# A change to a kernel

A Trainium2 kernel in raw Bass. Each change is traced through the code before it is run; then its result is given, and at the end why.

## The inputs

From the reference program:

~~~python
D_MODEL = 1024
BATCH = 1
SEQ = 1024
DEPTH = 2
GRID_W = 64
CTX_LEN = 256
ROPE_THETA = 10000.0
Q_BLOCK = 128
EPS = 1e-6
HALF_WIDTH = D_MODEL // 2
A_HEAD_DIM = 64
A_HEADS = HALF_WIDTH // A_HEAD_DIM
A_KV_HEADS = 2
A_WIDTH = A_HEADS * A_HEAD_DIM
A_KV_WIDTH = A_KV_HEADS * A_HEAD_DIM
B_HEAD_DIM = 128
B_HEADS = HALF_WIDTH // B_HEAD_DIM
B_WIDTH = B_HEADS * B_HEAD_DIM
B_CONV = 3
B_CHUNK = 128
IN_EVEN = A_WIDTH + 2 * A_KV_WIDTH + 4 * B_WIDTH + 4 * B_HEADS
MIX_EVEN = A_WIDTH + B_WIDTH
C_HEAD_DIM = 64
C_V_DIM = 2 * C_HEAD_DIM
C_HEADS = HALF_WIDTH // C_V_DIM
C_WIDTH = C_HEADS * C_V_DIM
D_HEADS = 4
D_Q_LORA = 256
D_KV_LORA = 128
D_NOPE = 64
D_ROPE = 32
D_V_DIM = HALF_WIDTH // D_HEADS
D_WIDTH = D_HEADS * D_V_DIM
IN_ODD = 3 * C_WIDTH + D_Q_LORA + D_KV_LORA + D_ROPE
MIX_ODD = C_WIDTH + D_WIDTH
N_EXPERTS = 32
N_GROUPS = 4
TOP_K = 2
D_EXPERT = 512
MOE_BLOCK = 128
kernel_name = "hybrid_gqa_mlstm_diffattn_mla_moe_prefix_dit"
~~~

The reference program's inputs, by name, type and shape:

~~~text
x: float32 [1, 1024, 1024]
c: float32 [1, 1024]
ctx: float32 [1, 256, 1024]
c_ctx: float32 [1024]
w_ada: float32 [2, 1024, 6144]
b_ada: float32 [2, 6144]
g_mix: float32 [2, 1024]
g_ffn: float32 [2, 1024]
e_w_in: float32 [1, 1024, 2832]
e_w_out: float32 [1, 1024, 1024]
e_g_q: float32 [1, 64]
e_g_k: float32 [1, 64]
e_conv_w: float32 [1, 3, 1024]
e_conv_b: float32 [1, 1024]
e_b_gates: float32 [1, 16]
e_g_h: float32 [1, 512]
o_w_in: float32 [1, 1024, 1952]
o_w_out: float32 [1, 1024, 1024]
o_g_qc: float32 [1, 64]
o_g_kc: float32 [1, 64]
o_lam: float32 [1, 4, 64]
o_g_sub: float32 [1, 128]
o_g_cq: float32 [1, 256]
o_w_uq: float32 [1, 256, 384]
o_g_ckv: float32 [1, 128]
o_w_ukv: float32 [1, 128, 768]
o_g_qd: float32 [1, 96]
o_g_kd: float32 [1, 96]
w_router: float32 [1024, 32]
b_router: float32 [32]
w1: float32 [2, 32, 1024, 512]
w3: float32 [2, 32, 1024, 512]
w2: float32 [2, 32, 512, 1024]
~~~

## The kernel

This version passes the check below. Parts that the changes do not touch are left out, as marked.

~~~python
import math
from contextlib import ExitStack
import numpy as np
import concourse.bass as bass
from concourse import mybir
F32 = mybir.dt.float32
I32 = mybir.dt.int32
U32 = mybir.dt.uint32
F32R = mybir.dt.float32r
ALU = mybir.AluOpType
ACT = mybir.ActivationFunctionType
AX = mybir.AxisListType
P = 128
D = 1024
KD = D // P
SEQ, CTX = 1024, 256
T = SEQ + CTX
NT, NTC = T // P, CTX // P
# ... lines 19 to 23 left out
BH, BD = 4, 128
# ... lines 25 to 52 left out
    def up(self, k=1):
        self.k += k
        return self.sem, k
# ... lines 56 to 70 left out
    def own():
        dve.wait_ge(*c.now())
# ... lines 73 to 92 left out
COLS_A = 96
# ... lines 94 to 96 left out
NCHUNK = 2 * 6 * D // 512
EARLY = 2 * D // 512
LAST = range(NCHUNK - 8, NCHUNK)
# ... lines 100 to 109 left out
        mm = pe.matmul(ps[:, (at + m) * 2:(at + m) * 2 + 2], row[:, m * P:(m + 1) * P], L.pick[:, :], start=True, stop=True)
    mm.then_inc(done, 1)
def ada_load(eng, A, q, dst, done):
    layer, col = q // (NCHUNK // 2), q % (NCHUNK // 2) * 512
# ... lines 114 to 123 left out
def modulation(nc, g, A, L):
    with nc.cleanup_on_exit():
        last = nc.alloc_sbuf_tensor("wa_last", [P, KD * 512], F32)
        zT, qT = (ap[:, :, :].rearrange("p a t -> p (a t)") for ap in (L.zT, L.qT))
        wa = [ap.rearrange("p (k n) -> p k n", k=KD) for ap in (zT[:, 0:KD * 512], zT[:, KD * 512:2 * KD * 512], qT[:, 0:KD * 512], last[:, :])]
# ... lines 129 to 142 left out
        with nc.Block() as block:
            @block.sync
            def _(sp):
                sp.dma_start(rows_a[:, :], A["b_ada"].rearrange("l (a p) -> (l a) p", p=P)).then_inc(vec_in, 16)
                for at, name, pat in ((COL_C, "c", "a (k p) -> (a k) p"), (COL_CC, "c_ctx", "(k p) -> k p"),
                                      (COL_GMIX, "g_mix", "a (k p) -> (a k) p"), (COL_GFFN, "g_ffn", "a (k p) -> (a k) p"),
                                      (COL_CW, "e_conv_w", "a w (k p) -> (a w k) p"), (COL_CB, "e_conv_b", "a (k p) -> (a k) p")):
                    src = A[name].rearrange(pat, p=P)
# ... lines 151 to 163 left out
            def _(pe):
                pe.wait_ge(const_in, 16)
                pe.wait_ge(vec_in, 16 * 7)
                pe.transpose(ps_cols[:, 0:COLS_A], rows_a[:, :], g.ident[0:COLS_A, 0:COLS_A])
                pe.transpose(ps_cols[:, 128:128 + COLS_B], rows_b[:, :], g.ident[0:COLS_B, 0:COLS_B]).then_inc(turned, 1)
                pe.wait_ge(silu_done, 1)
                pe.wait_ge(picked, 1)
                def turn(q):
                    pe.wait_ge(row_out, q + 1)
                    ada_turn(pe, L, ps_mt, 4 * q, mrow[:, q % 2, :], mod_turned)
                for q in range(EARLY):
                    pe.wait_ge(w_in[q], 16)
                    if q >= 2:
                        pe.wait_ge(row_out, q - 1)
                    ada_product(pe, L, ps_mod[:, q % 2, :], wa[q], mod_mm)
                    if q:
                        turn(q - 1)
                turn(EARLY - 1)
            @block.scalar
            def _(act):
                act.wait_ge(c.sem, 3)
                act.activation(th[:, :], g.cols[:, 0:2 * KD], ACT.Tanh, scale=0.5).then_inc(tanh_done, 1)
                for q in range(EARLY):
                    act.wait_ge(mod_mm, q + 1)
                    if q >= 2:
                        act.wait_ge(mod_turned, q - 1)
                    act.copy(mrow[:, q % 2, :], ps_mod[:, q % 2, :]).then_inc(row_out, 1)
                    if q == 1:
                        for h in range(2):
                            act.wait_ge(L.x_in[h], 16)
                            act.activation(ps_sq[:, h, :], L.x[:, h, :], ACT.Square, accum_out=L.xs[:, h, 0:1]).then_inc(x_sq, 1)
# ... lines 195 to 238 left out
    for first, second, op, at in ((cos, sin, ALU.subtract, 0), (sin, cos, ALU.add, 1)):
# ... lines 240 to 261 left out
def modulation_of(g, layer, i, h, k):
    kind = 1 if isinstance(i, int) and i == 0 else 0
    return g.gain[:, layer, 0, k:k + 1, kind], g.mod[:, layer * 48 + V_SH1 * KD + k:layer * 48 + V_SH1 * KD + k + 1, kind]
def even_project(nc, g, A, L):
    QK = AW + AKW
    Z0, V0 = W_Z, W_V
    with nc.cleanup_on_exit():
        w, x = L.w, L.x
        hT = nc.alloc_sbuf_tensor("hT", [P, 2, KD, P], F32)
        S = Shared()
        qk = nc.alloc_sbuf_tensor("qk", [P, QK], F32)
        S.sq = nc.alloc_sbuf_tensor("sq", [P, QK], F32)
        S.nrm = nc.alloc_sbuf_tensor("nrm", [P, QK], F32)
        qkr = S.sq
        S.ra = nc.alloc_sbuf_tensor("ra", [P, AH + AKV, AD // 2], F32)
        S.rb = nc.alloc_sbuf_tensor("rb", [P, AH + AKV, AD // 2], F32)
        vo = nc.alloc_sbuf_tensor("vo", [P, 2 * BW], F32)
        S.ss = nc.alloc_sbuf_tensor("hn_ss", [P, 16], F32)
        S.r = nc.alloc_sbuf_tensor("hn_r", [P, 16], F32)
        S.s1 = nc.alloc_sbuf_tensor("hn_s1", [P, 16], F32)
        S.s2 = nc.alloc_sbuf_tensor("hn_s2", [P, 16], F32)
# ... lines 283 to 286 left out
        def s(name):
            return nc.alloc_semaphore("ep_" + name)
# ... lines 289 to 299 left out
            def _(sp):
                with sp.Fori(0, PAIRS - 1) as j:
                    for h in range(2):
                        sp.wait_ge(t_done, j * 4 + 2 * h + 2)
                        sp.dma_start(x[:, h, :], A["x"][0, bass.ds(j * 256 + h * P, P), :]).then_inc(x_in[h], 16)
            @block.gpsimd
            def _(pool):
                pool.memset(zeros[:, :], 0.0).then_inc(zeroed, 1)
                pool.wait_ge(zeroed, 1)
                pool.wait_ge(L.w_in[2], 16)
                rows = g.y_dram.rearrange("(b p) d -> p b d", p=P)
                for half in range(2):
                    pool.dma_start(rows[:, :, half * 512:(half + 1) * 512],
                                   zeros[:, :].unsqueeze(1).to_broadcast([P, YB, 512])).then_inc(filled, 16)
                pool.wait_ge(filled, 32)
# ... lines 315 to 486 left out
def even_mlstm(nc, g, A, L):
    NC = 64
    def s(name):
        return nc.alloc_semaphore("ml_" + name)
    with nc.cleanup_on_exit():
# ... lines 492 to 503 left out
        row_dram = nc.dram_tensor("ml_rows", (2, 2, NC, P), F32, kind="Internal").ap()
        staging = nc.alloc_sbuf_tensor("ml_staging", [P, 4, 4, BH, P], F32)
        qs, ks, qa, tm = (staging[:, :, n, :, :] for n in range(4))
        LATE = LAST[0] - EARLY
        VV, HW = 4 * BH * (P + 4), 2 * BH * P
# ... lines 509 to 511 left out
        wa = [staging[:, 2 * n:2 * n + 2, :, :, :].rearrange("p a b h t -> p (a b h t)").rearrange("p (k n) -> p k n", n=512) for n in range(2)]
# ... lines 513 to 522 left out
        ps_c = nc.alloc_psum_tensor("ml_ps_c", [P, 2, 512], F32)
# ... lines 524 to 528 left out
        ada_in = [s(f"ada_in{b}") for b in range(len(wa))]
        ada_mm, ada_row, ada_turned, ada_done = s("ada_mm"), s("ada_row"), s("ada_turned"), s("ada_done")
# ... lines 531 to 538 left out
        def sums(d, h):
# ... lines 540 to 551 left out
        with nc.Block() as block:
            @block.sync
            def _(sp):
# ... lines 555 to 567 left out
                def rows_in(b, step):
                    d, row = b % 2, step * 4 + 4 * (b // 2)
                    for n in range(2):
                        src = row_dram[n, d:d + 1, bass.ds(row, BH), :].rearrange("d r t -> d (r t)")
# ... lines 572 to 694 left out
            def _(act):
                act.sem_inc(w_ready, 4)
                act.sem_inc(kg_ready, 2)
                def ada_out(n):
                    act.wait_ge(ada_mm, n + 1)
                    if n >= 2:
                        act.wait_ge(ada_turned, n - 1)
                    act.copy(mrow[:, n % 2, :], ps_c[:, n % 2, :]).then_inc(ada_row, 1)
                def middle(cc):
                    if cc > 2:
                        act.wait_ge(z_out, cc - 2)
                    act.activation(yb[cc % 3], L.zT[:, cc, :], ACT.Identity, scale=halfw[:, cc + 8:cc + 9], bias=halfw[:, cc + 24:cc + 25]).then_inc(mid_out, 1)
                def gate(cc):
# ... lines 708 to 710 left out
                    act.activation(tb[cc % 2], yb[cc % 3], ACT.Tanh, scale=BD ** 0.5 if cc < 4 else 1.0).then_inc(t_out, 1)
# ... lines 712 to 715 left out
                act.activation(a_col, bcum, ACT.Exp, scale=-1.0).then_inc(gate_exp, 1)
                act.wait_ge(gate_exp, 1)
                act.activation(g_col, a_col, ACT.Ln, bias=g.ones[:, 0:1]).then_inc(gate_ln, 1)
# ... lines 719 to 723 left out
                act.activation(ai_row, mx_row, ACT.Exp, scale=-1.0, bias=m_col[:, 1:2]).then_inc(ga, 1)
                act.activation(g_row, a_row, ACT.Exp, bias=m_col[:, 2:3]).then_inc(ga, 1)
                act.wait_ge(gd, 7)
                act.activation(em_col, em_col, ACT.Exp, scale=-1.0).then_inc(ga, 1)
# ... lines 728 to 739 left out
                act.wait_ge(ada_turned, LATE)
# ... lines 741 to 755 left out
            def _(dve):
                def own():
                    dve.wait_ge(*c.now())
                taps = lambda ap, a: ap.rearrange("p (w k) -> p w k", k=8)[:, :, a:a + 4]
                for a, scale in ((0, 0.5 * BD ** -0.5), (4, 0.5)):
                    dve.tensor_scalar(taps(halfw[:, :], a), taps(g.cols[:, COL_CW:COL_CW + 32], a), scale, None, ALU.mult).then_inc(taps_in, 1)
# ... lines 762 to 764 left out
                def convolve(cc):
# ... lines 766 to 775 left out
                    dve.sem_inc(conv_out, 1)
# ... lines 777 to 809 left out
                dve.sem_inc(gd, 1)
# ... lines 811 to 819 left out
                dve.sem_inc(gd, 1)
# ... lines 821 to 830 left out
                dve.sem_inc(tabs_ready, 1)
# ... lines 832 to 835 left out
                dve.sem_inc(sw_ready, 2)
                dve.sem_inc(n_done, 2)
                dve.sem_inc(h_out, 2)
                dve.sem_inc(c_out, 4)
                dve.wait_ge(ada_turned, LATE)
                dve.tensor_tensor(g.mod[:, 4 * EARLY:4 * (EARLY + LATE), :], ps_n[:, 0, 0:8 * LATE].rearrange("p (a w) -> p a w", w=2),
                                  L.ba[:, 4 * EARLY:4 * (EARLY + LATE)].unsqueeze(2).to_broadcast([P, 4 * LATE, 2]), ALU.add).then_inc(ada_done, 1)
# ... lines 843 to 885 left out
def even_attend(nc, g, A, L):
# ... lines 887 to 897 left out
    for n, (t, j) in enumerate(pairs):
        first_chunk.append(k)
        k += len(chunks_of(t))
        groups = ntiles(t) // 2
        for i in range(max(groups, FIRST) + 1):
# ... lines 903 to 906 left out
            if i < groups:
# ... lines 908 to 914 left out
        done_groups.append(group_of[n, groups - 1] + 1)
# ... lines 916 to 920 left out
    def s(name):
        return nc.alloc_semaphore("ea_" + name)
    with nc.cleanup_on_exit():
        sx0 = nc.alloc_sbuf_tensor("ea_sx", [P, AKV, T], F32)
        sx = [L.zT[:, 4 + 2 * i:6 + 2 * i, :] for i in range(2)] + [sx0[:, :, :]]
        pT = nc.alloc_sbuf_tensor("ea_pT", [P, 2, NT, AKV, NJ * P], F32)
        mins = nc.alloc_sbuf_tensor("ea_mins", [P, 3, AKV, 4], F32)
# ... lines 928 to 933 stand in the diff
        c = Count(nc, "ea_dve_step")
# ... lines 935 to 940 stand in the diff
        def key_tiles(t, j):
# ... lines 942 to 947 stand in the diff
                    t, j = pairs[n]
                    a, b = chunks_of(t)[ci]
# ... lines 950 to 952 left out
                    for kv in range(AKV):
                        rows = slice(AD * kv, AD * kv + AD)
                        pe.matmul(ps_s[:, k % 2, kv, 0:b - a], L.qT[rows, j, t * P:(t + 1) * P], L.kT[rows, a:b],
                                  start=True, stop=True).then_inc(s_done, 1)
                def turn(n, i):
# ... lines 958 to 963 left out
                    for m in range(4):
                        kt, kv = 2 * i + m // 2, m % 2
                        mm = pe.transpose(ps_t[:, group % BANKS, m * P:(m + 1) * P], sx[n % 3][:, kv, kt * P:(kt + 1) * P], g.ident)
                    mm.then_inc(t_done, 1)
                def spread(t):
# ... lines 969 to 971 left out
                    for j in range(NJ):
                        for kv in range(AKV):
                            mm = pe.matmul(ps_t[AD * kv:AD * kv + AD, group % BANKS, j * P:(j + 1) * P],
                                           inv[:, t % 2, kv * NJ + j:kv * NJ + j + 1].to_broadcast([P, AD]), g.ident, start=True, stop=True)
# ... lines 976 to 991 left out
                for n, (t, j) in enumerate(pairs):
                    nc_ = len(chunks_of(pairs[n + 2][0])) if n + 2 < len(pairs) else 0
                    groups = ntiles(t) // 2
# ... lines 995 to 1011 left out
            def _(act):
                def exps(n):
# ... lines 1014 to 1017 left out
                    for kv in range(AKV):
                        act.wait_ge(m_ready, 2 * n + kv + 1)
                        act.activation(sx[n % 3][:, kv, 0:keys], sx[n % 3][:, kv, 0:keys], ACT.Exp, scale=-1.0,
                                       bias=mins[:, n % 3, kv, 3:4], accum_out=sums[:, t % 2, kv * NJ + j:kv * NJ + j + 1]).then_inc(e_done, 1)
# ... lines 1022 to 1031 left out
                def spread_out(t):
# ... lines 1033 to 1035 left out
                    act.copy(rb[:, t % 2, :], ps_t[:, r_group[t] % BANKS, :]).then_inc(t_act, 1)
# ... lines 1037 to 1049 left out
            def _(dve):
                def own():
                    dve.wait_ge(*c.now())
# ... lines 1053 to 1075 left out
                def inverse(t):
# ... lines 1077 to 1079 left out
                    dve.reciprocal(inv[:, t % 2, :], sums[:, t % 2, :]).then_inc(inv_ready, 1)
# ... lines 1081 to 1102 left out
def broadcast_rows(pe, g, ps, col, done):
    for k in range(KD):
        mm = pe.matmul(ps[:, k * P:(k + 1) * P], col[:, k:k + 1].to_broadcast([P, P]), g.ident, start=True, stop=True)
    mm.then_inc(done, 1)
def mix_out(nc, g, A, layer, M, R):
    tag = f"mo{layer}_"
    HW = 512
    def s(name):
        return nc.alloc_semaphore(tag + name)
    tiles = [(tile0 + j, kind) for count, tile0, kind in M.sections for j in range(2 * count)]
    N = len(tiles)
    kinds = []
    for _, kind in tiles:
        if kind not in kinds:
            kinds.append(kind)
    NROW = 3 * len(kinds)
    NH = 1 if M.turned else 2
    with nc.cleanup_on_exit():
# ... lines 1121 to 1127 left out
        sq = nc.alloc_sbuf_tensor(tag + "sq", [P, 4, HW], F32)
        nh = N * M.heads
        ss, rs, s1, s2 = (nc.alloc_sbuf_tensor(tag + n, [P, nh], F32) for n in ("ss", "rs", "s1", "s2"))
# ... lines 1131 to 1137 stand in the diff
        ps_r = nc.alloc_psum_tensor(tag + "ps_r", [P, 512], F32)
        ps_l = nc.alloc_psum_tensor(tag + "ps_l", [P, 512], F32)
        c = Count(nc, tag + "dve_step")
        pc = Count(nc, tag + "pool_step")
# ... lines 1142 to 1144 left out
        x_in, x_st = [s(f"x_in{b}") for b in range(4)], [s(f"x_st{b}") for b in range(4)]
        f_st = [s("f_st0"), s("f_st1")]
        stats, normed = s("stats"), s("normed")
# ... lines 1148 to 1155 stand in the diff
            @block.sync
            def _(sp):
                if M.gate is not None:
                    sp.dma_start(M.gate[:, 0:2, :], M.gate_rows[:, 0:2, :]).then_inc(gate_in[0], 16)
                for n in range(4):
                    if M.turned and n < 2:
                        for h in range(2):
                            at = h * HW // 2 + 2 * n * HALF
# ... lines 1164 to 1167 left out
                for n in range(4):
                    sp.dma_start(x[:, n, :], M.x_from(tiles[n][0])).then_inc(x_in[n], 16)
# ... lines 1170 to 1187 stand in the diff
                    sp.dma_start(R.f_dram[tile * P:(tile + 1) * P, :], f[:, n % 2, :]).then_inc(f_st[n % 2], 16)
# ... lines 1189 to 1196 stand in the diff
                    sp.wait_ge(x_st[b], 16 * len(range(b, N, 4)))
                for b in range(2):
                    sp.wait_ge(f_st[b], 16 * len(range(b, N, 2)))
            @block.gpsimd
            def _(pool):
                def own():
                    pool.wait_ge(*pc.now())
                for n, (tile, kind) in enumerate(tiles):
                    pool.wait_ge(stats, 1 + sum(n >= a for a, _ in groups[1:]))
# ... lines 1206 to 1208 left out
                    pool.tensor_tensor(r3, r3, rs[:, n * M.heads:(n + 1) * M.heads].unsqueeze(2).to_broadcast([P, M.heads, HW // M.heads]), ALU.mult).then_inc(*pc.up())
                    own()
                    last = pool.tensor_tensor(r3, r3, M.gain, ALU.mult)
                    if M.gate is not None:
                        last.then_inc(*pc.up())
                        pool.wait_ge(gate_in[n >= 2], 16)
                        pool.tensor_scalar(M.gate[:, n, :], M.gate[:, n, :], 0.5, 0.5, ALU.mult, ALU.add).then_inc(*pc.up())
# ... lines 1216 to 1229 stand in the diff
                for kind in kinds:
                    for col in (g.mod[:, layer * 48 + V_G1 * KD:layer * 48 + V_G1 * KD + KD, kind],
                                g.gain[:, layer, 1, :, kind],
                                g.mod[:, layer * 48 + V_SH2 * KD:layer * 48 + V_SH2 * KD + KD, kind]):
                        if n > 1:
                            pe.wait_ge(row_out, n - 1)
                        broadcast_rows(pe, g, ps_row[n % 2], col, row_mm)
                        n += 1
                def cat(n):
                    tile = tiles[n][0]
                    pe.wait_ge(normed, n + 1)
# ... lines 1241 to 1244 left out
                    for half in range(2 - NH, 2):
                        for k in range(4):
                            mm = pe.transpose(ps_c[:, half, k * P:(k + 1) * P], M.halves[half](tile)[:, k * P:(k + 1) * P], g.ident)
# ... lines 1248 to 1261 left out
                def turn_f(n):
# ... lines 1263 to 1265 left out
                    for half in range(2):
                        for k in range(4 * half, 4 * half + 4):
                            mm = pe.transpose(ps_f[:, half, (k % 4) * P:(k % 4) * P + P], f[:, n % 2, k * P:(k + 1) * P], g.ident)
# ... lines 1269 to 1279 left out
                    mm.then_inc(r_done, 1)
                def fold(n):
                    pe.wait_ge(parts_out, n + 1)
# ... lines 1283 to 1291 stand in the diff
                        turn_f(n - 1)
                    if n + 1 < N:
# ... lines 1294 to 1305 stand in the diff
                fold(N - 1)
            @block.scalar
            def _(act):
                for n in range(NROW):
                    act.wait_ge(row_mm, n + 1)
                    act.copy(rows[:, n, :], ps_row[n % 2]).then_inc(row_out, 1)
                def cat_out(n):
                    if n > 1:
                        act.wait_ge(o_done, n - 1)
                    for half in range(2 - NH, 2):
                        act.wait_ge(c_done, NH * n + half + NH - 1)
                        act.copy(cT[:, n % 2, 4 * half:4 * half + 4, :], ps_c[:, half, :].rearrange("p (k t) -> p k t", t=P)).then_inc(c_act, 1)
                def f_out(n):
                    if n:
                        act.wait_ge(r_done, n)
                    for half in range(2):
                        act.wait_ge(f_done, 2 * n + half + 1)
                        act.copy(fT[:, 4 * half:4 * half + 4, :], ps_f[:, half, :].rearrange("p (k t) -> p k t", t=P)).then_inc(f_act, 1)
# ... lines 1324 to 1326 left out
                def parts_of(n):
# ... lines 1328 to 1330 left out
                    act.copy(parts[:, :], ps_r[:, 0:P]).then_inc(parts_out, 1)
                def logits(n):
# ... lines 1333 to 1335 left out
                    act.activation(lg[:, n % 2, :], ps_l[:, 0:NE], ACT.Tanh, scale=0.5).then_inc(lg_ready, 1)
                cat_out(0)
                for n in range(N):
# ... lines 1339 to 1341 left out
                        cat_out(n + 1)
                    squares(n)
                    if n > 1:
# ... lines 1345 to 1356 stand in the diff
                logits(N - 1)
            @block.vector
            def _(dve):
                def own():
                    dve.wait_ge(*c.now())
                hd = HW // M.heads
                for a, b in groups:
                    own()
                    part, at = M.rows[:, tiles[a][0]:tiles[b - 1][0] + 1, :], slice(a * M.heads, b * M.heads)
                    dve.tensor_tensor(sq[:, 0:b - a, :], part, part, ALU.mult).then_inc(*c.up())
                    own()
                    dve.tensor_reduce(ss[:, at].rearrange("p (t n) -> p t n", t=b - a), sq[:, 0:b - a, :].rearrange("p t (n d) -> p t n d", d=hd),
# ... lines 1369 to 1373 left out
                    dve.sem_inc(stats, 1)
# ... lines 1375 to 1377 left out
                for n, (tile, kind) in enumerate(tiles):
                    base, h = 3 * kinds.index(kind), n % 2
# ... lines 1380 to 1393 left out
                    dve.scalar_tensor_tensor(out=f[:, h, :], in0=x[:, n % 4, :], scalar=xs[:, h, 2:3], in1=rows[:, base + 1, :],
                                             op0=ALU.mult, op1=ALU.mult).then_inc(*c.up())
                    own()
                    dve.tensor_tensor(f[:, h, :], f[:, h, :], rows[:, base + 2, :], ALU.add).then_inc(f_ready, 1)
# ... lines 1398 to 1406 stand in the diff
                                             op0=ALU.add, op1=ALU.mult).then_inc(*c.up())
                scores(N - 2)
                scores(N - 1)
def even_mix(g, A, L):
    M = Shared()
    M.sections = [(1, 0, 1), (NTL // 2, NTC, 0)]
    M.w_out = A["e_w_out"][0]
    M.x_rows = lambda t: g.x_dram[t * P:(t + 1) * P, :]
    M.x_from = lambda t: A["ctx"][0, t * P:(t + 1) * P, :] if t < NTC else A["x"][0, (t - NTC) * P:(t - NTC + 1) * P, :]
    M.heads, M.rows = BH, L.hb[:, :, :]
    M.gain = g.bc["e_g_h"].rearrange("p (n d) -> p n d", d=BD)
    M.gate = L.qT[:, :, :].rearrange("p a t -> p (a t)").rearrange("p (n d) -> p n d", d=BW)
    M.gate_rows = g.vo_dram[:, BW:2 * BW].rearrange("(t p) n -> p t n", p=P)
    M.room = L.zT[:, 4:8, :].rearrange("p a t -> p (a t)")
    M.turned = lambda t, k: L.catT[:, k, t * P:(t + 1) * P]
    M.halves = (None, lambda t: L.hb[:, t, :])
    M.early, M.late = 0, LAST
# ... lines 1424 to 1435 left out
def odd_front(nc, g, A, L, R):
# ... lines 1437 to 1442 left out
    def s(name):
        return nc.alloc_semaphore("of_" + name)
    with nc.cleanup_on_exit():
# ... lines 1446 to 1456 left out
        zT = nc.alloc_sbuf_tensor("of_zT", [P, 3, P], F32)
# ... lines 1458 to 1466 left out
        bank = {"q": 0, "k": 1, "v": 2, "l": 3}
# ... lines 1468 to 1478 left out
        with nc.Block() as block:
            @block.sync
            def _(sp):
# ... lines 1482 to 1491 left out
                for name, (at, width) in GO.items():
                    src = A[name].rearrange("a b d -> a (b d)") if name == "o_lam" else A[name]
                    sp.dma_start(L.go[:, at:at + width], src.partition_broadcast(P)).then_inc(g_in, 16)
# ... lines 1495 to 1511 left out
            def _(pool):
                for n in range(NT):
                    if n:
                        pool.wait_ge(t_done, n)
                        pool.wait_ge(x_sq, n)
                    for k in range(2):
                        pool.indirect_dma_start(out=y[:, k, :], out_offset=None, in_=R.y_dram,
                                                in_offset=bass.IndirectOffsetOnAxis(R.dest[:, 2 * n + k:2 * n + k + 1].bitcast(U32), 0)).then_inc(y_in, 16)
                pool.wait_ge(y_in, 32 * NT)
# ... lines 1521 to 1575 left out
                def up(n):
                    pe.wait_ge(zt_out, n + 1)
                    pe.wait_ge(out["l"], n + 1)
                    pe.wait_ge(out["k"], n + 1)
                    if n:
                        pe.wait_ge(lt_out, n)
                    else:
                        pe.wait_ge(up_in, 16)
                        pe.wait_ge(w_in["uq"], 16)
                    if lat(n):
                        for k in range(2):
                            pe.matmul(ps_r[:, bank["l"], 0:QW], zT[:, k, :], wuq[:, k, :], start=k == 0, stop=k == 1)
                    for half, ps in enumerate((ps_r[:, bank["k"], 0:KV], ps_x[:, 0, 0:KV])):
                        mm = pe.matmul(ps, zT[:, 2, :], wukv[:, half * KV:(half + 1) * KV], start=True, stop=True)
                    mm.then_inc(u_done, 1)
# ... lines 1591 to 1608 left out
            def _(act):
                act.wait_ge(row_mm, 1)
                act.copy(ctx_row, ps_a[:, :, :]).then_inc(row_out, 1)
                def scale_y(n):
                    act.wait_ge(y_in, 32 * (n + 1))
                    act.activation(y[:, 0, :], y[:, 0, :], ACT.Copy, scale=R.gate[:, n, 0:1]).then_inc(y_scaled, 1)
# ... lines 1615 to 1617 left out
                def modulate(n):
# ... lines 1619 to 1621 left out
                    kind = 0 if lat(n) else 1
                    for k in range(KD if n else KD // 2):
                        m = act.activation(hT[:, n % 2, k, :], ps_a[:, k // 4, (k % 4) * P:(k % 4 + 1) * P], ACT.Identity,
                                           scale=g.gain[:, 1, 0, k:k + 1, kind], bias=g.mod[:, 48 + V_SH1 * KD + k:48 + V_SH1 * KD + k + 1, kind])
# ... lines 1626 to 1635 left out
                def k_out(n):
# ... lines 1637 to 1639 left out
                    act.copy(qk[:, CW:], ps_r[:, bank["k"], :]).then_inc(out["k"], 1)
# ... lines 1641 to 1722 left out
                def own():
                    dve.wait_ge(*c.now())
# ... lines 1725 to 1839 left out
def odd_attend(nc, g, A, L):
# ... lines 1841 to 1845 left out
    NC, NG_ = len(CHUNKS), len(GROUPS)
    jobs, job_of, mixes = [], [], []
    for n, (t, kind, i) in enumerate(units):
# ... lines 1849 to 1854 left out
    def s(name):
        return nc.alloc_semaphore("oa_" + name)
    with nc.cleanup_on_exit():
        sx, pT = L.sx, L.pT
        mins = nc.alloc_sbuf_tensor("oa_mins", [P, 3, 2, 4], F32)
        sums = nc.alloc_sbuf_tensor("oa_sums", [P, 3, 2], F32)
# ... lines 1861 to 1868 left out
        with nc.Block() as block:
            @block.sync
            def _(sp):
                rows = g.v_dram.rearrange("(t p) d -> p t d", p=P)
                sp.dma_start(L.vc[:, :, :], rows[:, 0:NT - 1, 0:CW]).then_inc(vc_in, 16)
                sp.dma_start(L.vc_last, g.v_dram[(NT - 1) * P:T, 0:CW]).then_inc(vc_in, 16)
                sp.dma_start(L.vd[:, :, :], rows[:, :, CW:]).then_inc(vd_in, 16)
            @block.tensor
            def _(pe):
                def scores(n, ci):
                    t, kind, i = units[n]
# ... lines 1880 to 1902 left out
                def values(J, gi):
                    n, m = jobs[J]
                    t, kind, i = units[n]
# ... lines 1906 to 1920 left out
                for n in range(N):
                    turns = [(J, gi) for J in jobs_in(n) for gi in range(NG_)]
                    late = [(J, gi) for J in jobs_in(n - 1) for gi in range(NG_)] if n else []
# ... lines 1924 to 1955 left out
            def _(dve):
                def own():
                    dve.wait_ge(*c.now())
# ... lines 1959 to 1982 left out
                def result(J):
                    n, m = jobs[J]
                    t, kind, i = units[n]
# ... lines 1986 to 2009 left out
    M = Shared()
    M.sections = [(NTL // 2, 0, 0)]
    M.w_out = A["o_w_out"][0]
    M.x_rows = lambda t: g.x_dram[t * P + CTX:(t + 1) * P + CTX, :]
    M.x_from = M.x_rows
    M.heads, M.rows = CH, L.cat[:, :, 0:CW]
    M.gain = L.gain["o_g_sub"].unsqueeze(1).to_broadcast([P, CH, CV])
    M.gate = None
    M.room = L.room[:, :]
    M.turned = None
    M.halves = (lambda t: L.cat[:, t, 0:CW], lambda t: L.cat[:, t, CW:])
    M.early, M.late = min(FIXED * CHUNKS, EARLY_SLOTS), ()
    return M
def route(nc, g, A, layer, R, nt, early, block):
# ... lines 2024 to 2027 left out
    def s(name):
        return nc.alloc_semaphore(tag + name)
# ... lines 2030 to 2039 left out
    spread, spread2, col = sb("spread", P), sb("spread2", P), sb("col", 16)
# ... lines 2041 to 2048 left out
    ps_c = R.ps_y[:, 0, :]
    ps_d = R.ps_y[:, 1, :]
    ps_l = R.ps_l[:, :]
# ... lines 2052 to 2060 left out
    def _(pool):
        for ap, pattern, base_at, step in ((down[:, :], [[-1, PER]], PER, 0), (number[:, :], [[1, NE]], 0, 0),
                                           (tok[:, :], [[4 * P, nt]], QU, 4), (row_no[:, :], [[1, LISTW]], 0, 0)):
            pool.iota(ap, pattern=pattern, base=base_at, channel_multiplier=step, allow_small_or_imprecise_dtypes=True).then_inc(consts, 1)
    @block.sync
    def _(sp):
        for q in range(early, fixed * CHUNKS):
            load_chunk(sp, A, layer, R, q // CHUNKS, q // CHUNKS, q % CHUNKS)
        sp.wait_ge(R.tabled, 1)
        for u in range(fixed, RING // CHUNKS):
            e = expert_of(sp, R, u)
            for q in range(u * CHUNKS, (u + 1) * CHUNKS):
                load_chunk(sp, A, layer, R, e, u, q - u * CHUNKS)
    @block.tensor
    def _(pe):
        pe.wait_ge(assigned, 1)
        pe.matmul(ps_b[:, 0:n], g.ones, tmp[:, 0:n], start=True, stop=True).then_inc(counted, 1)
        pe.matmul(ps_a[:, 0:n], g.consts[:, 2 * P:3 * P], tmp[:, 0:n], start=True, stop=False)
        for t in range(1, nt):
            mm = pe.matmul(ps_a[:, t * NE:n], g.ones, tmp[:, 0:n - t * NE], start=False, stop=t == nt - 1)
        mm.then_inc(counted, 1)
        pe.wait_ge(ranked, 1)
        pe.matmul(ps_c[:, 0:NE], spread[0:NE, :], choose[0:NE, :], start=True, stop=True).then_inc(sorted_, 1)
        pe.wait_ge(based, 1)
        pe.matmul(ps_d[:, 0:NE], spread2[0:NE, :], g.ident[0:NE, 0:NE], start=True, stop=True).then_inc(base_in, 1)
        pe.wait_ge(low_in, 1)
        for a in range(2 * nt):
            pe.wait_ge(high_in, a + 1)
            for q in range(P // UNIT):
                mm = pe.matmul(ps_l[q * UNIT:(q + 1) * UNIT, 0:LISTW], low[:, a, :], high[:, a * LISTW:(a + 1) * LISTW], start=a == 0, stop=a == 2 * nt - 1)
        mm.then_inc(list_mm, 1)
    @block.vector
    def _(dve):
        def own():
            dve.wait_ge(*c.now())
# ... lines 2096 to 2211 left out
def load_chunk(sp, A, layer, R, e, u, c):
    slot = (u * CHUNKS + c) % RING
    name, part = (("w1", "w3")[c % 2], c // 2) if c < 4 else ("w2", c - 4)
    src = A[name][layer, bass.ds(e, 1), :, :].rearrange("o (p c k) n -> c p (o k n)", p=P, c=2)[part]
    sp.dma_start(R.slots[slot].rearrange("p h n -> p (h n)"), src).then_inc(R.w_in[slot], 16)
def experts(nc, g, A, layer, M, R, block):
    tag = f"ex{layer}_"
    def s(name):
        return nc.alloc_semaphore(tag + name)
# ... lines 2221 to 2267 left out
    def _(pool):
# ... lines 2269 to 2291 left out
        for at in range(1, AHEAD):
# ... lines 2293 to 2298 left out
        for at in range(AHEAD):
            pool.wait_ge(gathered[at], fours * 16 + 16)
        pool.sem_inc(idx_seen, 1)
    @block.tensor
    def _(pe):
        pe.sem_inc(y_out, 1)
# ... lines 2305 to 2307 left out
        def up(u, gb):
            pe.wait_ge(x_turned, gb + 2)
            pe.wait_ge(h_ready, gb + 1)
            for c in range(0, 4, 2):
                take(u, c)
                take(u, c + 1)
                at = (u * CHUNKS + c) % RING
                w = R.pair(at).rearrange("p a h n -> p a (h n)")
                for kk in range(4):
                    for n in range(QU):
                        rows, k = slice(n * UNIT, (n + 1) * UNIT), 2 * c + kk
                        mm = pe.matmul(ps_h[rows, :], xT[:, k * UNIT:(k + 1) * UNIT], w[:, :, kk * DE + n * P:kk * DE + (n + 1) * P], start=k == 0, stop=k == KD - 1)
                        if kk % 2 == 0 and n == 0:
                            mm.then_inc(w_used, 1)
            mm.then_inc(up_done, 1)
# ... lines 2323 to 2337 left out
        pe.sem_inc(w_used, 2)
# ... lines 2339 to 2350 left out
        for reached in (x_turned, up_done, y_done):
            pe.sem_inc(reached, AHEAD)
    @block.scalar
    def _(act):
        act.sem_inc(th_used, 1)
        for b in range(AHEAD):
            act.sem_inc(y_st[b], 16)
        def gate(gb):
            act.wait_ge(up_done, gb + 1)
            act.wait_ge(th_used, gb + 1)
            act.activation(th, ps_h[:, 0:P], ACT.Tanh, scale=0.5).then_inc(th_done, 1)
        def store(now, b, uses):
            act.wait_ge(y_done, now)
            act.wait_ge(y_st[b], uses * 16 + 16)
            for n in range(QU):
                w = act.copy(y[b * UNIT:(b + 1) * UNIT, n * 256:(n + 1) * 256], ps_y[n * UNIT:(n + 1) * UNIT, :])
            w.then_inc(y_out, 1)
            act.wait_ge(y_out, now + 1)
            act.dma_start(R.y_dram[bass.ds(now * UNIT + -UNIT, UNIT), :], y[b * UNIT:(b + 1) * UNIT, :]).then_inc(y_st[b], 16)
# ... lines 2370 to 2382 left out
        act.sem_inc(written, 1)
    @block.vector
    def _(dve):
        dve.sem_inc(h_ready, 1)
# ... lines 2387 to 2410 left out
        dve.sem_inc(th_used, AHEAD)
def combine(nc, g, A, M, R, block):
    def s(name):
        return nc.alloc_semaphore("cb_" + name)
# ... lines 2415 to 2424 left out
    def _(sp):
        for n in range(NTL):
            sp.wait_ge(x_new, n + 1)
            sp.dma_start(R.final(n), x(n)).then_inc(x_st, 16)
        sp.wait_ge(x_st, 16 * NTL)
    @block.gpsimd
    def _(pool):
        total = pool.value_load(R.table[0:1, NE:NE + 1], min_val=2 * NE, max_val=MAXB)
        for b in range(AHEAD):
            stores = nc.s_assert_within((total + (AHEAD - 1 - b)) // AHEAD + 1, 2, MAXB // AHEAD + 2, skip_runtime_bounds_check_because="MAXB rounds at most, two at least for an expert")
            pool.wait_ge(R.y_st[b], stores * 16)
        pool.sem_inc(R.stored, 1)
        for n in range(NTL):
            for k in range(2):
                pool.indirect_dma_start(out=y[n][:, k, :], out_offset=None, in_=R.y_dram,
                                        in_offset=bass.IndirectOffsetOnAxis(R.dest[:, 2 * n + k:2 * n + k + 1].bitcast(U32), 0)).then_inc(y_in[n], 16)
        for n in range(NTL):
            pool.wait_ge(y_in[n], 32)
    @block.tensor
    def _(pe):
        broadcast_rows(pe, g, ps_row, g.mod[:, 48 + V_G2 * KD:48 + V_G2 * KD + KD, 0], row_mm)
        for n in range(1, NTL, 2):
            pe.wait_ge(y_in[n], 32)
            pe.wait_ge(gated, n // 2 + 1)
            if n > 4:
                pe.wait_ge(x_used, n - 3)
            elif n > 1:
                pe.wait_ge(row_out, 1)
            for half in range(2):
                for k in range(2):
                    mm = pe.matmul(ps[n // 2 % 2][:, half * 512:(half + 1) * 512], diag[:, n - 1 + k, :], y[n][:, k, half * 512:(half + 1) * 512], start=k == 0, stop=k == 1)
            mm.then_inc(summed, 1)
    @block.scalar
    def _(act):
        act.wait_ge(row_mm, 1)
        act.copy(row, ps_row).then_inc(row_out, 1)
        for n in range(1, NTL, 2):
            for k in range(2):
                w = act.activation(diag[:, n - 1 + k, :], g.ident, ACT.Copy, scale=R.gate[:, n, k:k + 1])
            w.then_inc(gated, 1)
        for n in range(0, NTL, 2):
            act.wait_ge(y_in[n], 32)
            act.activation(y[n][:, 0, :], y[n][:, 0, :], ACT.Copy, scale=R.gate[:, n, 0:1]).then_inc(y_scaled, 1)
    @block.vector
    def _(dve):
        dve.wait_ge(row_out, 1)
        dve.wait_ge(R.x_in, 16 * NTL)
        for n in range(NTL):
            if n % 2 == 0:
                dve.wait_ge(y_scaled, n // 2 + 1)
                dve.scalar_tensor_tensor(out=y[n][:, 0, :], in0=y[n][:, 1, :], scalar=R.gate[:, n, 1:2], in1=y[n][:, 0, :], op0=ALU.mult, op1=ALU.add).then_inc(y_added, 1)
                dve.wait_ge(y_added, n // 2 + 1)
                dve.tensor_tensor(y[n][:, 0, :], y[n][:, 0, :], row, ALU.mult).then_inc(x_used, 1)
            else:
                dve.wait_ge(summed, n // 2 + 1)
                dve.tensor_tensor(y[n][:, 0, :], ps[n // 2 % 2], row, ALU.mult).then_inc(x_used, 1)
            dve.wait_ge(x_used, n + 1)
            dve.tensor_tensor(x(n), x(n), y[n][:, 0, :], ALU.add).then_inc(x_new, 1)
def ffn(nc, g, A, layer, M, R, nt, upto):
    with nc.cleanup_on_exit():
        with nc.cleanup_on_exit():
# ... lines 2486 to 2498 left out
            R.ps_y = nc.alloc_psum_tensor(f"ps_y{layer}", [P, 2, 512], F32)
            R.ps_l = nc.alloc_psum_tensor(f"ps_l{layer}", [P, 512], F32)
# ... lines 2501 to 2506 left out
def build(nc, A, out, upto=99, only=None):
    g = Shared()
    g.x_dram = nc.dram_tensor("x_stream", (T, D), F32, kind="Internal").ap()
    g.consts = nc.alloc_sbuf_tensor("consts_sb", [P, NCONST], F32)
    g.ident = g.consts[:, 0:P]
    g.ones = g.consts[:, P:2 * P]
    g.cols = nc.alloc_sbuf_tensor("cols", [P, COLS_B], F32)
    g.mod = nc.alloc_sbuf_tensor("mod", [P, 96, 2], F32)
    g.gain = nc.alloc_sbuf_tensor("gain", [P, 2, 2, KD, 2], F32)
    g.cs = nc.alloc_sbuf_tensor("cs", [P, KD, 32], F32)
    g.ba = nc.alloc_sbuf_tensor("ba", [P, COLS_A], F32)
    g.pick = nc.alloc_sbuf_tensor("pick", [P, 2], F32)
    g.rope = nc.alloc_sbuf_tensor("rope_sb", [P, NT, 96], F32)
# ... lines 2520 to 2525 stand in the diff
    g.y_dram = R.y_dram = nc.dram_tensor("y_dram", (P * YB, D), F32, kind="Internal").ap()
    R.dest = nc.alloc_sbuf_tensor("dest", [P, 2 * NT], I32)
    R.gate = nc.alloc_sbuf_tensor("gate", [P, NT, 2], F32)
    g.v_dram = nc.dram_tensor("v_dram", (T, CW + DH * DV), F32, kind="Internal").ap()
    R.scores = nc.alloc_sbuf_tensor("scores", [P, NT, NE], F32)
    with nc.cleanup_on_exit():
        L = Shared()
        L.qT = nc.alloc_sbuf_tensor("qT", [P, 4, T], F32)
# ... lines 2534 to 2536 left out
        L.zT = nc.alloc_sbuf_tensor("zT", [P, 8, T], F32)
        L.cs, L.ba, L.pick = g.cs, g.ba, g.pick
# ... lines 2539 to 2550 left out
        if only is None or 2 in only:
# ... lines 2552 to 2558 left out
        M = even_mix(g, A, L)
# ... lines 2560 to 2599 left out
        M = odd_mix(g, A, L)
# ... lines 2601 to 2606 left out
    at, out = 0, {}
# ... lines 2608 to 2654 left out
~~~

## The check

Each version is built for the chip and then run in the instruction-level simulator with its race detector on. The run must end, and the outputs must be finite and agree with the reference within bounds. A version can fail by a data race, a semaphore race, a deadlock, NaN or inf, wrong values, a read of memory that it has not written, or a refusal by the build. The simulator fills memory that was never written with NaN and refuses most reads of bytes that still belong to an earlier tile. The race detector takes semaphore waits and drains, with what follows from them, as order. Queue order serves between TensorE's matmuls and transposes, except in the row-tile case below; on another engine it does not order a compute instruction's write after an earlier compute instruction's read, whatever the distance. It also counts as data races, when nothing orders them, two engines on one PSUM bank and 32-partition quadrant, reads included; two matmuls from different row tiles of one tiling mode into one bank and quadrant; and two Pool instructions in which different Q7 cores both read or both write the same 16 partitions, the cores being counted from each operand's start partition. A wait on an engine's compute instruction covers its earlier compute instructions. Most reads of SBUF or PSUM bytes last written under another tensor's name are refused, padding included.

## Change 1, to the kernel above

~~~diff
--- before.py
+++ after.py
@@ -928,6 +928,8 @@
         sums = nc.alloc_sbuf_tensor("ea_sums", [P, 2, AH], F32)
         inv = nc.alloc_sbuf_tensor("ea_inv", [P, 2, AH], F32)
         rb = nc.alloc_sbuf_tensor("ea_rb", [P, 2, NJ * P], F32)
+        slab = nc.alloc_sbuf_tensor("ea_slab", [P, 4, 512], F32)
+        slabs = [(j, k) for j in range(len(LAST)) for k in range(KD)]
         ps_s = nc.alloc_psum_tensor("ea_ps_s", [P, 2, AKV, 512], F32)
         ps_t = nc.alloc_psum_tensor("ea_ps_t", [P, BANKS, 512], F32)
         ps_o = nc.alloc_psum_tensor("ea_ps_o", [P, 512], F32)
@@ -935,6 +937,7 @@
         s_done, s_out, m_ready, e_done = s("s_done"), s("s_out"), s("m_ready"), s("e_done")
         t_done, t_act, t_dve = s("t_done"), s("t_act"), s("t_dve")
         inv_ready, o_done, o_out = s("inv_ready"), s("o_done"), s("o_out")
+        slab_in, slab_scaled, slab_added, sum_st = [s(f"slab_in{b}") for b in range(4)], s("slab_scaled"), s("slab_added"), s("sum_st")
         def turned(eng, group):
             who, value = turn_of[group]
             eng.wait_ge(t_act if who == "act" else t_dve, value)
@@ -942,6 +945,34 @@
             n = ntiles(t)
             return range((n * j + NJ - 1) // NJ, (n * (j + 1) + NJ - 1) // NJ)
         with nc.Block() as block:
+            @block.sync
+            def _(sp):
+                def store(j):
+                    sp.wait_ge(slab_added, (j + 1) * KD)
+                    sp.dma_start(g.late_dram[:, j, :], slab[:, ((j + 1) * KD - 1) % 4, :]).then_inc(sum_st, 16)
+                for n, (j, k) in enumerate(slabs):
+                    if k == 3 and j:
+                        store(j - 1)
+                        sp.wait_ge(sum_st, 16 * j)
+                    elif n >= 4:
+                        sp.wait_ge(slab_added, n - 2)
+                    layer, col = LAST[j] // (NCHUNK // 2), LAST[j] % (NCHUNK // 2) * 512
+                    sp.dma_start(slab[:, n % 4, :], A["w_ada"][layer, k * P:(k + 1) * P, col:col + 512]).then_inc(slab_in[n % 4], 16)
+                store(len(LAST) - 1)
+                sp.wait_ge(sum_st, 16 * len(LAST))
+            @block.gpsimd
+            def _(pool):
+                for n, (j, k) in enumerate(slabs):
+                    pool.wait_ge(slab_in[n % 4], 16 * (n // 4 + 1))
+                    w = pool.tensor_scalar(slab[:, n % 4, :], slab[:, n % 4, :], g.cs[:, k, 0:1], None, ALU.mult)
+                    if k == 0:
+                        w.then_inc(slab_added, 1)
+                        pool.sem_inc(slab_scaled, 1)
+                    else:
+                        w.then_inc(slab_scaled, 1)
+                        pool.wait_ge(slab_scaled, n + 1)
+                        pool.wait_ge(slab_added, n)
+                        pool.tensor_tensor(slab[:, n % 4, :], slab[:, n % 4, :], slab[:, (n - 1) % 4, :], ALU.add).then_inc(slab_added, 1)
             @block.tensor
             def _(pe):
                 def scores(n, ci):
@@ -1131,7 +1162,8 @@
         xs = nc.alloc_sbuf_tensor(tag + "xs", [P, 2, 8], F32)
         lg = nc.alloc_sbuf_tensor(tag + "lg", [P, 2, NE], F32)
         parts = nc.alloc_sbuf_tensor(tag + "parts", [P, P], F32)
-        wa = nc.alloc_sbuf_tensor(tag + "wa", [P, KD, 512], F32) if M.late else None
+        sums = nc.alloc_sbuf_tensor(tag + "sums", [P, len(M.late), 512], F32) if M.late else None
+        lrow = sq[:, 0, :]
         ps_c = nc.alloc_psum_tensor(tag + "ps_c", [P, 2, 512], F32)
         ps_o = nc.alloc_psum_tensor(tag + "ps_o", [P, D], F32)
         ps_f = nc.alloc_psum_tensor(tag + "ps_f", [P, 2, 512], F32)
@@ -1148,8 +1180,8 @@
         c_done, c_act, o_done, o_free = s("c_done"), s("c_act"), s("o_done"), s("o_free")
         x_new, x_sq, f_ready, f_done, f_act = s("x_new"), s("x_sq"), s("f_ready"), s("f_done"), s("f_act")
         r_done, parts_out, l_done, lg_ready, lg_used = s("r_done"), s("parts_out"), s("l_done"), s("lg_ready"), s("lg_used")
-        ada_in, ada_half, ada_row, ada_turned = (s("ada_in0"), s("ada_in1")), s("ada_half"), s("ada_row"), s("ada_turned")
-        ada_scaled = s("ada_scaled")
+        ada_in, ada_sum, ada_row, ada_turned = s("ada_in"), s("ada_sum"), s("ada_row"), s("ada_turned")
+        late_at = {2 + 2 * a: a for a in range(len(M.late) // 4)}
         ps_row = (ps_o[:, :], ps_c[:, :, :].rearrange("p a n -> p (a n)"))
         groups = [(0, 2)] + [(a, min(a + 4, N)) for a in range(2, N, 4)]
         with nc.Block() as block:
@@ -1170,18 +1202,9 @@
                 if M.gate is not None:
                     sp.dma_start(M.gate[:, 2:N, :], M.gate_rows[:, 2:N, :]).then_inc(gate_in[1], 16)
                 sp.dma_start(wr[:, :, :], A["w_router"].rearrange("(k p) e -> p k e", p=P)).then_inc(r_in, 16)
-                def late(j, half):
-                    if j:
-                        sp.wait_ge((ada_row, ada_half)[half], j)
-                    layer_, col = M.late[j] // (NCHUNK // 2), M.late[j] % (NCHUNK // 2) * 512
-                    src = A["w_ada"][layer_, half * HW:(half + 1) * HW, col:col + 512].rearrange("(k p) n -> p k n", p=P)
-                    sp.dma_start(wa[:, 4 * half:4 * half + 4, :], src).then_inc(ada_in[half], 16)
                 if M.late:
-                    late(0, 0)
-                    late(0, 1)
+                    sp.dma_start(sums[:, :, :], g.late_dram).then_inc(ada_in, 16)
                 for n, (tile, kind) in enumerate(tiles):
-                    if 0 < n < len(M.late):
-                        late(n, 0)
                     sp.wait_ge(x_new, n + 1)
                     sp.dma_start(M.x_rows(tile), x[:, n % 4, :]).then_inc(x_st[n % 4], 16)
                     sp.wait_ge(f_ready, n + 1)
@@ -1189,8 +1212,6 @@
                     if n + 4 < N:
                         sp.wait_ge(x_st[n % 4], 16 * (n // 4 + 1))
                         sp.dma_start(x[:, n % 4, :], M.x_from(tiles[n + 4][0])).then_inc(x_in[n % 4], 16)
-                    if n + 1 < len(M.late):
-                        late(n + 1, 1)
                     if n < M.early:
                         load_chunk(sp, A, layer, R, n // CHUNKS, n // CHUNKS, n % CHUNKS)
                 for b in range(4):
@@ -1216,14 +1237,6 @@
                         own()
                         last = pool.tensor_tensor(r, r, M.gate[:, n, :], ALU.mult)
                     last.then_inc(normed, 1)
-                    pool.wait_ge(normed, n + 1)
-                    if 1 < n <= len(M.late) + 1:
-                        pool.wait_ge(ada_scaled, n - 1)
-                        pool.tensor_tensor(wa[:, 0:4, :], wa[:, 0:4, :], wa[:, 4:8, :], ALU.add).then_inc(ada_half, 1)
-                        pool.wait_ge(ada_half, n - 1)
-                        pool.tensor_tensor(wa[:, 0:2, :], wa[:, 0:2, :], wa[:, 2:4, :], ALU.add).then_inc(*pc.up())
-                        own()
-                        pool.tensor_tensor(M.gate[:, n - 2, :], wa[:, 0, :], wa[:, 1, :], ALU.add).then_inc(ada_row, 1)
             @block.tensor
             def _(pe):
                 n = 0
@@ -1283,9 +1296,24 @@
                     if n:
                         pe.wait_ge(lg_ready, n)
                     pe.matmul(ps_l[:, 0:NE], parts[:, :], g.consts[:, FOLD:FOLD + NE], start=True, stop=True).then_inc(l_done, 1)
+                def late_sum(a):
+                    pe.wait_ge(ada_in, 16)
+                    for j in range(4):
+                        mm = pe.matmul(ps_c[32 * j:32 * j + 32, 0, :], g.ones[:, 0:32], sums[:, 4 * a + j, :], start=True, stop=True)
+                    mm.then_inc(ada_sum, 1)
+                def late_turn(a):
+                    pe.wait_ge(ada_row, a + 1)
+                    each = g.ident.rearrange("p (j w) -> p j w", w=32)[:, :, 0]
+                    for m in range(4):
+                        mm = pe.matmul(ps_l[:, 64 + 16 * a + 4 * m:64 + 16 * a + 4 * m + 4], lrow[:, m * P:(m + 1) * P], each, start=True, stop=True)
+                    mm.then_inc(ada_turned, 1)
                 cat(0)
                 for n in range(N):
                     out(n)
+                    if n in late_at:
+                        late_sum(late_at[n])
+                    if n - 1 in late_at:
+                        late_turn(late_at[n - 1])
                     if n > 1:
                         fold(n - 2)
                     if n:
@@ -1294,12 +1322,6 @@
                         cat(n + 1)
                     if n:
                         router(n - 1)
-                if M.late:
-                    pe.wait_ge(ada_row, len(M.late))
-                    for j in range(len(M.late)):
-                        for m in range(4):
-                            mm = pe.matmul(ps_c[:, 0, 4 * j + m:4 * j + m + 1], M.gate[:, j, m * P:(m + 1) * P], g.ones[:, 0:1], start=True, stop=True)
-                    mm.then_inc(ada_turned, 1)
                 turn_f(N - 1)
                 fold(N - 2)
                 router(N - 1)
@@ -1345,12 +1367,12 @@
                         logits(n - 2)
                     if n:
                         parts_of(n - 1)
-                    if n < len(M.late):
-                        for half in (1, 0):
-                            act.wait_ge(ada_in[half], 16 * n + 16)
-                            for k in range(4 * half, 4 * half + 4):
-                                w_scaled = act.activation(wa[:, k, :], wa[:, k, :], ACT.Copy, scale=g.cs[:, k, 0:1])
-                        w_scaled.then_inc(ada_scaled, 1)
+                    if n in late_at:
+                        act.wait_ge(stats, len(groups))
+                        act.wait_ge(ada_sum, late_at[n] + 1)
+                        if late_at[n]:
+                            act.wait_ge(ada_turned, late_at[n])
+                        act.copy(lrow, ps_c[:, 0, :]).then_inc(ada_row, 1)
                 f_out(N - 1)
                 logits(N - 2)
                 parts_of(N - 1)
@@ -1398,9 +1420,11 @@
                     if n > 1:
                         scores(n - 2)
                 if M.late:
-                    dve.wait_ge(ada_turned, 1)
-                    at = slice(4 * M.late[0], 4 * M.late[-1] + 4)
-                    dve.tensor_tensor(g.mod[:, at, 0], ps_c[:, 0, 0:4 * len(M.late)], g.ba[:, at], ALU.add).then_inc(*c.up())
+                    dve.wait_ge(ada_turned, len(M.late) // 4)
+                    for a in range(len(M.late) // 4):
+                        at = slice(4 * M.late[4 * a], 4 * M.late[4 * a] + 16)
+                        dve.tensor_tensor(g.mod[:, at, 0].rearrange("p (j m) -> p j m", m=4), ps_l[:, 64 + 16 * a:80 + 16 * a].rearrange("p (m j) -> p j m", m=4),
+                                          g.ba[:, at].rearrange("p (j m) -> p j m", m=4), ALU.add).then_inc(*c.up())
                     own()
                     scale, gain = 48 + V_SC2 * KD, COL_GFFN + KD
                     dve.scalar_tensor_tensor(out=g.gain[:, 1, 1, :, 0], in0=g.mod[:, scale:scale + KD, 0], scalar=1.0, in1=g.cols[:, gain:gain + KD],
@@ -2520,6 +2544,7 @@
     g.gbc = nc.alloc_sbuf_tensor("gbc", [P, GB_N], F32)
     g.broadcasts = [(n, g.gbc[:, GB[n][0]:GB[n][0] + GB[n][1]]) for n in GB]
     g.bc = {n: g.gbc[:, GB[n][0]:GB[n][0] + GB[n][1]] for n in GB}
+    g.late_dram = nc.dram_tensor("late_dram", (P, len(LAST), 512), F32, kind="Internal").ap()
     g.vo_dram = nc.dram_tensor("vo_dram", (T, 2 * BW), F32, kind="Internal").ap()
     R = Shared()
     R.f_dram = nc.dram_tensor("f_dram", (T, D), F32, kind="Internal").ap()
~~~

### Trace

1. Hunks in order.
 - even_attend allocates `slab` [P,4,512] (8 KiB per partition) and the list `slabs`, 8*8 = 64 pairs (j,k).
 - New semaphores `slab_in0..3`, `slab_scaled`, `slab_added`, `sum_st`.
 - A new sync block (load slabs, store sums to `g.late_dram`) and a new gpsimd block (scale, add).
 - mix_out: `wa` [P,8,512] becomes `sums` [P,8,512]; `lrow` is `sq[:, 0, :]`.
 - Semaphores `ada_half` and `ada_scaled` go, `ada_sum` comes; `late_at` = {2: 0, 4: 1}.
 - sync: `late(...)` goes; one load of `sums` replaces it.
 - pool: the late additions go, with their waits on `normed`, `ada_scaled` and `ada_half`.
 - tensor: `late_sum` into `ps_c` half 0, `late_turn` into `ps_l` columns 64..95; the tail matmuls into `ps_c` go.
 - scalar: the scaling of `wa` goes; `lrow` is copied out of `ps_c[:, 0, :]`.
 - vector: the final addition reads `ps_l` where it read `ps_c`.
 - build: `late_dram` (P, 8, 512).

2. Constants. NCHUNK = 24, LAST = 16..23. `LAST[j] // 12` = 1, columns (4..11)*512, inside 6*1024. `A["w_ada"][layer, k*P:(k+1)*P, ...]` gives 128 rows by 512. Rows k*128+p meet scalar `g.cs[:, k, 0:1]`; the removed ACT code scaled the same row blocks by the same column, so the mathematics matches.

3. Can a slab be overwritten early? Slot n%4 last held n-4, whose last reader is the add of n-3. `sp.wait_ge(slab_added, n - 2)` waits for that add: n=4 waits 2, n=63 waits 61. At k==3 with j=1, n=11: the slot held n=7, the finished sum. `store(0)` waits slab_added 8, sends it, then `sum_st` 16 is awaited before the load. The k=0 slab n=8 does not read slot 3. Closed by `sp.wait_ge(sum_st, 16 * j)`.

4. Pool chain. n=0: load awaited, scale increments `slab_added` to 1; `pool.sem_inc(slab_scaled, 1)` may fire before the scale ends, since a sequencer increment is no completion signal, by the Trainium skill's PSUM page. n=1: scale brings `slab_scaled` to 2; the waits are scaled 2 and added 1. The scale of n=0 is covered by `slab_added`, not by the early increment. n=8: scale gives `slab_added` 9; n=9 waits scaled 10, added 9. n=63: scaled 64, added 63. Both operands and the in-place output are thus covered, all on partitions 0..127, so each Q7 core keeps its own partitions. Every increment comes from one engine. Closed.

5. Can two loads in flight share a semaphore? `slab_in[b]` has one load outstanding, since slot reuse requires pool progress past the previous load. `sum_st` has one store outstanding at a time. The final wait is 16*8 = 128, so `late_dram` is written before the block ends. No deadlock: load 8j+3 needs only slabs up to 8j-1, already issued.

6. Space. `sums` is 8*512*4 = 16384 bytes, as `wa` was. `slab` adds 8192 bytes in even_attend; allocations in `build` that are still live there are left out, so the total cannot be formed.

7. `late_sum(0)` at n=2: four matmuls, 32 output columns each, at partitions 0, 32, 64, 96 of `ps_c` bank 0, N = 512 fp32 = one bank. They are different column tiles in different quadrants. `M.turned` is set, so NH = 1 and `cat` uses half 1 only; half 0 is free after the row copies. Row p of quadrant j is the partition sum of chunk 4a+j. `sums` is covered by `pe.wait_ge(ada_in, 16)`. `late_sum(1)` at n=4 overwrites bank 0 after PE passed `ada_row` 1 at n=3, so ACT's read is over.

8. `lrow` shares `sq` with the statistics. `act.wait_ge(stats, len(groups))` waits for 3 groups, (0,2), (2,6), (6,10); the DVE runs them all before its tile loop. The second copy, at n=4, waits `ada_turned` 1, after `late_turn(0)` read it. The output of `squares` is left out.

9. `late_turn`: `each` picks columns 0, 32, 64, 96 of the identity, so column 64+16a+4m+j receives chunk 4a+j, piece m. The DVE reads "(m j) -> p j m" into `g.mod` from 64+16a as "(j m)". The indices agree.

10. Does `late_turn` collide with ACT's read in `logits` on `ps_l`? At PE n=3 it waits `ada_row` 1. ACT at n=2 runs `logits(0)` and `parts_of(1)` before the copy that increments `ada_row`, and a wait on an engine's compute instruction covers its earlier compute instructions. The next `ps_l` write, `fold(1)`, comes later on PE, with `logits(1)` waiting on it. The same holds at n=5 with `logits(2)`. No cycle: ACT's iteration 2 needs PE's iteration 2, and PE's `late_turn(0)` needs ACT's iteration 2. Closed.

11. Does the final DVE read collide? The old read was of `ps_c` bank 0, which no later PE or ACT instruction touched. The new one reads `ps_l[:, 64:96]`, while `ps_l` is [P,512] fp32, one bank, and `fold` writes `ps_l[:, 0:NE]` of that bank for every tile. On DVE, after the tile loop (ending with `scores(7)`), the wait is `ada_turned` 2, long since met; the two additions follow, and only then `scores(8)` and `scores(9)`.

12. PE's tail is `turn_f(9)`, `fold(8)`, `router(9)`, `fold(9)`. `fold(8)` waits `parts_out` 9 and `lg_ready` 8, both from ACT. Can either imply the DVE additions are over? The additions increment only `*c.up()`, the DVE's own counter. `f_ready` 10 comes from before the additions. The waits inside `turn_f`, `router` and `logits` are partly left out, but the semaphores that DVE raises for other engines, such as `f_ready` and `lg_used`, stand at pre-addition values there, and nothing raised after the additions can be needed before `fold(8)`, because `scores(8)` itself needs `lg_ready` 9.
 In the other direction, DVE's wait on `ada_turned` 2 does not cover `fold(8)`, issued later on PE. So a TensorE write and a VectorE read of one bank, all four quadrants, have no order. ACT's `logits(8)` read of the same bank is likewise unordered with the DVE read. The PSUM page of the Trainium skill counts both as collisions even at disjoint columns.

13. Other removals. The pool's `wait_ge(normed, n + 1)` guarded only the late additions' use of gate rows; the next tile works on other rows. The odd call has `M.late` = (), so `late_at` is empty.

14. Ranking. The slab ring, indices and `ps_c` reuse close. The one fault found is the shared `ps_l` bank at the end of even mix_out, unordered on every schedule. A build refusal for space in even_attend remains possible, but no line supports it. The race detector should report the bank conflict between the DVE addition and `fold(8)`, `logits(8)` or `fold(9)`.

Verdict before the run: it fails with a data race (chance of passing: 5 in 100).

### Result

The version failed with a data race.

~~~text
PsumBankConflict: PSUM bank conflict (core 0): PE WRITE(mo0_ps_l) and the earlier DVE READ(mo0_ps_l) both use PSUM bank 7, partitions 0-31, and nothing orders them: the earlier instruction is DVE instruction #1236 and engine PE is only synchronized with DVE instructions through #1233.
Prior Instruction I-8223 : DVE TensorTensor out=[dt.float32@mod_set+160:[[192, 128], [2, 16]]] in=[dt.float32@mo0_ps_l_set+80:[[512, 128], [1, 4], [4, 4]], dt.float32@ba_set+80:[[96, 128], [1, 16]]] op=AluOpType.add  update:S[mo0_dve_step]++1
Current Instruction I-7695 :  PE Matmult wait:S[mo0_lg_ready]>=8 out=[dt.float32@mo0_ps_l_set:[[512, 128], [1, 32]]] in=[dt.float32@consts_sb_set+800:[[832, 128], [1, 32]], dt.float32@mo0_parts_set:[[128, 128], [1, 128]]] start_tensor_calc=True stop_tensor_calc=True tile_size=(128, 128) tile_position=(0, 0)  update:S[mo0_l_done]++1
~~~

## Trying a fix

Step 12 found it. PE's write waiting `mo0_lg_ready` 8 is `fold(8)`; DVE #1236, reading `mo0_ps_l` from column 80, is the second late addition, while PE is synchronized only through #1233. A wait before `fold(N - 2)` also orders `logits(8)` and `fold(9)` behind both reads.

~~~diff
--- before.py
+++ after.py
@@ -1182,4 +1182,5 @@
         r_done, parts_out, l_done, lg_ready, lg_used = s("r_done"), s("parts_out"), s("l_done"), s("lg_ready"), s("lg_used")
         ada_in, ada_sum, ada_row, ada_turned = s("ada_in"), s("ada_sum"), s("ada_row"), s("ada_turned")
+        ada_added = s("ada_added")
         late_at = {2 + 2 * a: a for a in range(len(M.late) // 4)}
         ps_row = (ps_o[:, :], ps_c[:, :, :].rearrange("p a n -> p (a n)"))
@@ -1324,4 +1325,6 @@
                         router(n - 1)
                 turn_f(N - 1)
+                if M.late:
+                    pe.wait_ge(ada_added, len(M.late) // 4)
                 fold(N - 2)
                 router(N - 1)
@@ -1425,6 +1428,6 @@
                         at = slice(4 * M.late[4 * a], 4 * M.late[4 * a] + 16)
                         dve.tensor_tensor(g.mod[:, at, 0].rearrange("p (j m) -> p j m", m=4), ps_l[:, 64 + 16 * a:80 + 16 * a].rearrange("p (m j) -> p j m", m=4),
-                                          g.ba[:, at].rearrange("p (j m) -> p j m", m=4), ALU.add).then_inc(*c.up())
-                    own()
+                                          g.ba[:, at].rearrange("p (j m) -> p j m", m=4), ALU.add).then_inc(ada_added, 1)
+                    dve.wait_ge(ada_added, len(M.late) // 4)
                     scale, gain = 48 + V_SC2 * KD, COL_GFFN + KD
                     dve.scalar_tensor_tensor(out=g.gain[:, 1, 1, :, 0], in0=g.mod[:, scale:scale + KD, 0], scalar=1.0, in1=g.cols[:, gain:gain + KD],
~~~

Both additions raise `ada_added`, so `fold(8)` starts after their reads, and the gain computation still waits for their writes. The new risk is a deadlock: the DVE needs `scores(7)`, fed by `fold(7)` inside PE's loop, and `ada_turned` 2, both issued before the new wait. Left-out waits in the DVE loop are likely served by the loop and `turn_f(9)`. Later instructions have not yet run, so a hidden fault remains possible. Chance of passing: 90 in 100.

The patched version passed the check.

The pass confirms that the wait at `fold(8)` orders the bank and causes no deadlock in the simulator; the patched version was not run on a chip. The patch cures the fault and keeps the whole change. It gives up any overlap of PE's tail from `fold(8)` on with the end of the DVE's tile loop and its late additions. That left-out waits are served was a guess, and the run ended. No second printed place needs mending.

## Why change 1 failed

The deciding rule, stated by the check and by the PSUM page of the Trainium skill, goes by bank and 32-partition quadrant, so disjoint columns do not help. Before the change the final addition read bank 0 of `ps_c`, which no later printed instruction wrote, so it needed no order towards the folds.

A chip is exposed too: the PSUM page measured this pairing on trn2, with overlapping streams, as an error on every execute, and colliding readers mostly got wrong data.

The trace in hindsight. The trace's forecast was right. Steps 11 and 12 decided it: the DVE read moved onto the bank of `fold`, and neither `parts_out` 9 nor `lg_ready` 8 is raised after the additions.

Step 12 rests partly on left-out lines: that `scores(8)` needs `lg_ready` 9, and the waits in `turn_f`, `router` and `logits`; the message settles the order for `fold(8)`. The collision with `logits(8)` is likely but was not reported. Step 8 left `squares` open; the patched version leaves `lrow` in `sq` and passed. The space doubt of steps 6 and 14 is settled: both versions were built, and the patched version keeps `slab`.

To carry over. When a change moves a PSUM result into a bank that a running loop still uses, check that its reader is ordered against every access by another engine to that bank in the same 32-partition quadrants, reads included and in the loop's tail too, even when the columns are disjoint.
